# A change to a kernel

A Trainium2 kernel in raw Bass. Each change is traced through the code before it is run; then its result is given, and at the end why.

## The inputs

From the reference program:

~~~python
D_MODEL = 1024
BATCH = 1
SEQ = 512
DEPTH = 1
DEC_BATCH = 8
DEC_SEQ = 1
PAST_LEN = 4096
PAGE_SIZE = 128
HEAD_SIZE = 64
N_HEADS = D_MODEL // HEAD_SIZE
D_RWKV = N_HEADS * HEAD_SIZE
D_DECAY_LORA = 64
D_AAA_LORA = 64
D_GATE_LORA = 128
POOL_WINDOWS = (2, 4, 8, 16)
N_POOL_GROUPS = len(POOL_WINDOWS)
POOL_GROUP = D_MODEL // 8
D_POOL = N_POOL_GROUPS * POOL_GROUP
POOL_BUF = max(POOL_WINDOWS) - 1
D_FF = (D_MODEL * 11) // 4
CONV_W = 3
D_SHIFT = 3 * D_RWKV + D_DECAY_LORA + D_AAA_LORA + D_GATE_LORA
IN_COLS = D_SHIFT + D_POOL + 2 * D_MODEL
ALPHA = float((2 * DEPTH) ** 0.25)
BETA = float((8 * DEPTH) ** -0.25)
LN_EPS = 1e-5
GN_EPS = 64e-5
kernel_name = 'hybrid_pool_rwkv7_convffn_deepnorm_step'
~~~

The reference program's inputs, by name, type and shape:

~~~text
x_prompt: float32 [1, 512, 1024]
x_sample: float32 [8, 1, 1024]
state_shift: float32 [1, 8, 1024]
state_wkv: float32 [1, 8, 16, 64, 64]
state_pool: float32 [1, 8, 15, 512]
state_conv: float32 [1, 8, 2, 5632]
c_prompt: float32 [1, 1024]
c_sample: float32 [8, 1024]
ada_w: float32 [1, 1024, 6144]
ada_b: float32 [1, 6144]
w_in: float32 [1, 1024, 5888]
mu_shift: float32 [1, 3328]
decay_w0: float32 [1, 1024]
decay_up: float32 [1, 64, 1024]
aaa_a0: float32 [1, 1024]
aaa_up: float32 [1, 64, 1024]
gate_up: float32 [1, 128, 1024]
k_k: float32 [1, 1024]
k_a: float32 [1, 1024]
r_k: float32 [1, 16, 64]
gn_w: float32 [1, 1024]
gn_b: float32 [1, 1024]
w_branch_rwkv: float32 [1, 1024, 1024]
pool_w: float32 [1, 4, 128, 128]
pool_scale: float32 [1, 512]
w_branch_pool: float32 [1, 512, 1024]
w_out: float32 [1, 1024, 1024]
ln1_w: float32 [1, 1024]
ln1_b: float32 [1, 1024]
ffn_up: float32 [1, 1024, 5632]
conv_w: float32 [1, 3, 5632]
conv_b: float32 [1, 5632]
ffn_down: float32 [1, 2816, 1024]
ln2_w: float32 [1, 1024]
ln2_b: float32 [1, 1024]
~~~

## The kernel

This version passes the check below. Parts that the changes do not touch are left out, as marked.

~~~python
from contextlib import ExitStack
import concourse.bass as bass
import numpy as np
from concourse import mybir
F32 = mybir.dt.float32
F32R = mybir.dt.float32r
ALU = mybir.AluOpType
ACT = mybir.ActivationFunctionType
AX = mybir.AxisListType
P = 128
D = 1024
KT = D // P
T = 512
NS = 8
TN = T + NS
TC = TN + NS
HC = TC // 2
NMOD = 1 + NS
H = 16
HD = 64
C = 64
NJ = T // C
NPOOL = 4
PB = 15
FF = 2816
FT = FF // P
DSH = 3 * D + 256
ALPHA = 2.0 ** 0.25
LN_EPS = 1e-5
GN_EPS = 64e-5
DECAY = float(np.exp(-0.5))
LEVELS = 6
C_ID = 0
C_BO = 128
C_MI = 256
C_MS = 320
C_MN = 384
C_OFF = 448
C_I2 = C_OFF + 64 * LEVELS
C_SC = C_I2 + 64
C_IC = C_SC + T
C_EPS = C_IC + 16 * NPOOL
C_END = C_EPS + 2
# ... lines 44 to 65 left out
R_ML, R_PS = 80, 82
NPC = 10
Q_MU, Q_W0, Q_A0, Q_KK, Q_KA, Q_RK, Q_GW, Q_GB = 0, 3, 4, 5, 6, 7, 8, 9
B_LORA, B_RKV, B_POOL, B_BR, B_OUT, B_FF, B_DN = 0, 2, 26, 30, 62, 70, 114
ADA = 6 * KT
def rkv_slot(q):
    return (B_RKV + q) % 3
def pool_slot(q):
    return (B_POOL + q) % 3
def build(nc, i, o):
    es = ExitStack()
    with es:
        sems = {}
        def S(name):
            if name not in sems:
                sems[name] = es.enter_context(nc.semaphore(name))
            return sems[name]
        def sb(name, shape, dt=F32, ctx=es):
            return ctx.enter_context(nc.sbuf_tensor(name, shape, dt))
        def after(eng, name, n):
            if not isinstance(n, int) or n > 0:
                eng.wait_ge(S(name), n)
        def settle(eng):
            eng.sem_inc(S("settled"), 1)
        PJ = [es.enter_context(nc.psum_tensor(f"PJ{k}", [P, 2, 512], F32)) for k in range(2)]
        BB = es.enter_context(nc.psum_tensor("BB", [P, 4, 512], F32))
        B = [BB[:, k, :] for k in range(4)]
        CST = sb("CST", [P, C_END])
        PV = sb("PV", [P, 4, P])
        MOD = sb("MOD", [P, ADA, NMOD])
        Hh = sb("Hh", [P, KT, TC], F32R)
        Hl = sb("Hl", [P, KT, TC], F32R)
        RAW = sb("RAW", [P, 4, KT, P])
        Wh = sb("Wh", [P, 4, KT, P], F32R)
        Wl = sb("Wl", [P, 4, KT, P], F32R)
        SMP = sb("SMP", [P, KT, 6, NS])
        GS = sb("GS", [P, KT, NS])
        PLS = sb("PLS", [P, NPOOL, 16, NS])
        SCV = sb("SCV", [P, 2 * FT, NS, 2])
        UO = sb("UO", [P, 2 * FT, 2 + NS])
        G2 = sb("G2", [P, 2, NMOD])
        ACC = sb("ACC", [P, 4 * (2 + TN) + 4 * TN])
        YG = ACC[:, 0:KT * TN].rearrange("p (c t) -> p c t", c=KT)
        MO1 = YG
        FD = YG
        U = [[ACC[:, (2 * r + q) * (2 + TN):(2 * r + q + 1) * (2 + TN)] for q in range(2)] for r in range(2)]
        CV = [[ACC[:, 4 * (2 + TN) + (2 * r + q) * TN:4 * (2 + TN) + (2 * r + q + 1) * TN] for q in range(2)] for r in range(2)]
# ... lines 113 to 123 left out
        }
        def cols(w, e, k0=0, kn=KT):
            return wsrc[w][:, k0:k0 + kn, bass.ds(e * P, P)] if not isinstance(e, int) else wsrc[w][:, k0:k0 + kn, e * P:(e + 1) * P]
        BR_KN = (KT, KT, KT, NPOOL)
        DN_KN = (8, 8, FT - 16)
        def br_src(e, q):
            return (cols("in", 30 + e), cols("in", 38 + e), cols("rwkv", e), cols("pool", e, 0, NPOOL))[q]
        def ff_src(m, q):
            return cols("up", 2 * m + q // 2 + FT * (q % 2))
        def dn_src(e, q):
            return cols("down", e, 8 * q, DN_KN[q])
        pool_loads = [16 * n for n in (9, 10, 10, 10)]
        br_loads = [16 * n for n in (11, 11, 11, 1)]
        ff_loads = [n + 160 for n in br_loads]
        def w_load(sp, n, slot, src, kn=KT, ring=3):
            after(sp, "w_lo", n + 1 - ring)
            sp.dma_start(RAW[:, slot, 0:kn, :], src).then_inc(S(f"w_load{slot}"), 16)
        def kstep(pe, out, slot, kw, xh, xl, kx, first, last, nb=(HC, HC)):
            for w, x in ((Wh, xh), (Wh, xl), (Wl, xh)):
                c0 = 0
                for b in range(2):
                    mm = pe.matmul(out[:, b, 0:nb[b]], w[:, slot, kw, :], x[:, kx, c0:c0 + nb[b]],
                                   start=first and w is Wh and x is xh, stop=last and w is Wl)
                    c0 += nb[b]
            return mm
        with ExitStack() as sc:
            PR = sb("PR", [P, 4, P], ctx=sc)
            XT = sb("XT", [P, 5, D], ctx=sc)
            XN = XT
            CT0 = sb("CT0", [NMOD, D], ctx=sc)
            SH0 = sb("SH0", [NS, D], ctx=sc)
            CT = sb("CT", [P, KT, NMOD], ctx=sc)
            BST = sb("BST", [P, 2, 6], ctx=sc)
            MV = sb("MV", [P, 5, 2], ctx=sc)
            SD = sb("SD", [P, 5], ctx=sc)
            RS = sb("RS", [P, 5], ctx=sc)
            Hf = sb("Hf", [P, KT, TC], ctx=sc)
            SHO = sb("SHO", [NMOD, D], ctx=sc)
            SP0 = sb("SP0", [NS * PB, NPOOL * P], ctx=sc)
            SC0 = sb("SC0", [2 * NS, 2 * FF], ctx=sc)
            MR = SHO[:].rearrange("p (a b) -> p a b", a=2)
            AW = (RAW[:].rearrange("p a k d -> p (a k d)").rearrange("p (k d) -> p k d", k=KT),
                  ACC[:, 0:4 * KT * P].rearrange("p (k d) -> p k d", k=KT))
            def ada_src(q):
                return wsrc["ada"][:, :, bass.ds(q * 4 * P, 4 * P)]
            block = sc.enter_context(nc.Block())
            @block.sync
            def _(sp):
                sp.dma_start(CST[:], i["consts"]).then_inc(S("ld_cst"), 16)
                sp.dma_start(CT0[0:1, :], i["c_prompt"]).then_inc(S("ld_c"), 16)
                sp.dma_start(CT0[1:NMOD, :], i["c_sample"]).then_inc(S("ld_c"), 16)
# ... lines 175 to 214 left out
                def rows(q, b):
                    pe.wait_ge(S(f"ld_ada{b}"), (q - b) * 8 + 16)
                    after(pe, "mod_rows", q - 1)
                    settle(pe)
                    for k in range(KT):
                        mm = pe.matmul(B[2 + b][0:NMOD, :], CT[:, k, :], AW[b][:, k, :], start=k == 0, stop=k == KT - 1)
                    mm.then_inc(S("ada_used"), 1)
                def turn(q, b):
                    pe.wait_ge(S("mod_rows"), q + 1)
                    after(pe, "mod", q - 1)
                    settle(pe)
                    for s in range(4):
                        mm = pe.transpose(B[b][:, s * NMOD:(s + 1) * NMOD], MR[:, b, s * P:(s + 1) * P], ident[0:NMOD, 0:NMOD])
                    mm.then_inc(S("t_mod"), 1)
# ... lines 229 to 262 left out
            def _(act):
                act.wait_ge(S("t_c"), 1)
                act.activation(CT[:].rearrange("p a b -> p (a b)"), B[0][:, 0:KT * NMOD], ACT.Copy).then_inc(S("ct"), 1)
                def mod_rows(q, b):
                    act.wait_ge(S("ada_used"), q + 1)
                    after(act, "t_mod", q - 1)
                    act.activation(MR[:, b, :], B[2 + b][0:NMOD, :], ACT.Copy).then_inc(S("mod_rows"), 1)
                mod_rows(0, 0)
                mod_rows(1, 1)
                act.wait_ge(S("mv"), 5)
                act.activation(SD[:], MV[:, :, 1], ACT.Sqrt, bias=CST[:, C_EPS:C_EPS + 1]).then_inc(S("sd"), 1)
                with act.Fori(1, ADA // 8) as q2:
                    for b in range(2):
                        mod_rows(2 * q2 + b, b)
                act.wait_ge(S("mod1"), 2)
                for k in range(KT):
                    act.wait_ge(S("t_x"), k + 1)
                    act.activation(Hf[:, k, 0:T], B[k % 2], ACT.Identity, bias=MOD[:, k, 0:1],
                                   scale=MOD[:, KT + k, 0:1]).then_inc(S("hf"), 1)
                for k in range(KT):
                    act.wait_ge(S("hf"), KT + 1)
# ... lines 284 to 287 left out
            def _(dve):
# ... lines 289 to 304 left out
                dve.wait_ge(S("sd"), 1)
                dve.reciprocal(RS[:], SD[:]).then_inc(S("chain"), 1)
                dve.wait_ge(S("chain"), 8)
                for t in range(5):
# ... lines 309 to 311 left out
                with dve.Fori(0, ADA // 8) as q2:
                    for b in range(2):
                        dve.wait_ge(S("t_mod"), 2 * q2 + b + 1)
                        dve.tensor_tensor(MOD[:, bass.ds(8 * q2 + 4 * b, 4), :], B[b][:, 0:4 * NMOD].rearrange("p (a b) -> p a b", a=4),
                                          PV[:, 1, bass.ds(8 * q2 + 4 * b, 4)].unsqueeze(2).to_broadcast([P, 4, NMOD]), ALU.add).then_inc(S("mod"), 1)
                dve.wait_ge(S("mod"), ADA // 4)
                for a in (KT, 4 * KT):
# ... lines 319 to 337 left out
        HH = [slice(0, HD), slice(HD, P)]
        BKT_OF = {0: slice(1, 3), 1: slice(0, 2)}
        with ExitStack() as sc:
            WL = sb("WL", [P, P], ctx=sc)
            WG = sb("WG", [P, P], ctx=sc)
            TWA = sb("TWA", [P, TN], ctx=sc)
            SGL = sb("SGL", [P, TN], ctx=sc)
            A1 = sb("A1", [P, TC], ctx=sc)
            A2 = sb("A2", [P, 1 + TC], ctx=sc)
            PCT = sb("PCT", [P, NPC], ctx=sc)
            OM = sb("OM", [P, 5], ctx=sc)
            PCN = sb("PCN", [P, NPC], ctx=sc)
            XR = sb("XR", [P, TN], ctx=sc)
            XK = sb("XK", [P, TN], ctx=sc)
            VX = sb("VX", [P, C + TN], ctx=sc)
            SW = sb("SW", [P, TN], ctx=sc)
            AL = sb("AL", [P, TN], ctx=sc)
            G = sb("G", [P, TN], ctx=sc)
            LC = sb("LC", [P, T], ctx=sc)
            PP = sb("PP", [P, NJ, C + 1], ctx=sc)
            PI = sb("PI", [P, T], ctx=sc)
            KN = sb("KN", [P, TN], ctx=sc)
            KKN = sb("KKN", [P, TN], ctx=sc)
            SM = sb("SM", [P, TN], ctx=sc)
            K2 = sb("K2", [P, TN], ctx=sc)
            KB = sb("KB", [P, TN], ctx=sc)
            BV = sb("BV", [P, T], ctx=sc)
            AR = sb("AR", [P, 2, T], ctx=sc)
            BK = sb("BK", [P, NJ, 3, C], ctx=sc)
            RHO = sb("RHO", [P, T], ctx=sc)
            GH = sb("GH", [P, 2, NJ, C], ctx=sc)
            AN = sb("AN", [P, 2, NJ, C], ctx=sc)
            MT = sb("MT", [P, NJ, C], ctx=sc)
            MO = sb("MO", [P, 2, NJ, C], ctx=sc)
            TI = sb("TI", [P, NJ, C], ctx=sc)
            TT = sb("TT", [P, NJ, C], ctx=sc)
            XI = sb("XI", [P, NJ, C], ctx=sc)
            BT = sb("BT", [P, 2, NJ, C], ctx=sc)
            Z = sb("Z", [P, 2, NJ, C], ctx=sc)
            SV = sb("SV", [P, 2, NJ + 1, C], ctx=sc)
            RS1 = sb("RS1", [P, C], ctx=sc)
            YF = sb("YF", [P, T], ctx=sc)
            YQ = sb("YQ", [P, T], ctx=sc)
            WK = sb("WK", [C, 2, C], ctx=sc)
            I2 = CST[:, C_I2:C_I2 + C]
            block = sc.enter_context(nc.Block())
            def rows8(m):
                return m.unsqueeze(1).to_broadcast([P, NJ, C])
            def by8(m):
                return m[:, 0:T].rearrange("p (j t) -> p j t", j=NJ)
            TSTEPS = (1, 2, 1, 2, 1, 2, 1, 2, 1, 2, 1)
            @block.sync
            def _(sp):
                def block_in(n, slot, e):
                    if isinstance(n, int) and n < 3:
                        sp.dma_start(RAW[:, slot], cols("in", e)).then_inc(S(f"w_load{slot}"), 16)
                    else:
                        w_load(sp, n, slot, cols("in", e))
                def lora_up(c):
                    if not isinstance(c, int) or c > 0:
                        sp.wait_ge(S("mm_g"), c)
                    at = bass.ds(c * P, P)
                    sp.dma_start(WL[0:64, :], i["decay_up"][0][:, at]).then_inc(S("ld_up"), 16)
                    sp.dma_start(WL[64:P, :], i["aaa_up"][0][:, at]).then_inc(S("ld_up"), 16)
                    sp.dma_start(WG[:], i["gate_up"][0][:, at]).then_inc(S("ld_up"), 16)
                def wkv_out(c):
                    sp.wait_ge(S("wk"), c + 1)
                    sp.dma_start(o["wkv_p"][0, 0, bass.ds(2 * c, 2)].rearrange("h v k -> v h k"), WK[:]).then_inc(S("wk_out"), 16)
# ... lines 406 to 422 left out
            def _(pe):
                def project(n, slot, pj, k0, k1):
                    if k0 == 0:
                        pe.wait_ge(S("w_lo"), n + 1)
                    for k in range(k0, k1):
                        mm = kstep(pe, PJ[pj], slot, k, Hh, Hl, k, k == 0, k == KT - 1)
                    if k1 == KT:
                        mm.then_inc(S("prj"), 1)
# ... lines 431 to 444 left out
                def small(out, w, x, n, half):
                    for b in range(2):
                        mm = pe.matmul(out[:, b, 0:half], w, x[:, b * half:(b + 1) * half], start=True, stop=True)
                    return mm
                def tile(c, more):
# ... lines 450 to 459 left out
                    pe.wait_ge(S("kks"), c + 1)
                    small(PJ[0], bones, KN[:], P, 260).then_inc(S("mm_ss"), 1)
                    pe.wait_ge(S("gte"), c + 1)
                    pe.wait_ge(S("rk2"), c + 1)
# ... lines 464 to 534 left out
                    def outputs(j):
                        for h in range(2):
                            pe.matmul(B[2 + h][HH[h], j * C:(j + 1) * C], Z[:, h, j, :], GH[:, h, j, :], start=True, stop=False)
                        for h in range(2):
                            mm = pe.matmul(B[2 + h][HH[h], j * C:(j + 1) * C], SV[HH[h], h, j, :], RHO[HH[h], j * C:(j + 1) * C],
                                           start=False, stop=True)
                        return mm
# ... lines 542 to 573 left out
                    pe.wait_ge(S("yq"), c + 1)
                    small(PJ[1], bones, YQ[:], P, 256).then_inc(S("mm_var"), 1)
                for n in range(2):
                    project(n, n, n, 0, KT)
# ... lines 578 to 583 left out
            def _(act):
                def shift_in(n, pj, mu, om):
                    act.wait_ge(S("prj"), n + 1)
                    after(act, "xs", n)
                    act.activation(A1[:].rearrange("p (a b) -> p a b", a=2), PJ[pj][:, :, 0:HC], ACT.Copy, scale=om)
                    act.activation(A2[:, 1:1 + TC].rearrange("p (a b) -> p a b", a=2), PJ[pj][:, :, 0:HC], ACT.Copy,
                                   scale=mu).then_inc(S("prj_ev"), 1)
                def split(n, slot, loads):
                    act.wait_ge(S(f"w_load{slot}"), loads)
                    if not isinstance(n, int) or n >= 3:
                        act.wait_ge(S("prj"), n - 2)
                    act.activation(Wh[:, slot], RAW[:, slot], ACT.Copy).then_inc(S("w_hi"), 1)
                def loads(slot, c):
                    return 16 * ((1 if slot < 2 else 0) + c + 1)
                def tile(c, more):
                    two = lambda a: a.rearrange("p (a b) -> p a b", a=2)
                    act.wait_ge(S("mm_zw"), c + 1)
                    act.activation(two(SW[:]), PJ[1][:, :, 0:260], ACT.Sigmoid, bias=PCT[:, Q_W0:Q_W0 + 1]).then_inc(S("sigw"), 1)
                    act.wait_ge(S("mm_za"), c + 1)
                    act.activation(two(AL[:]), PJ[0][:, :, 0:260], ACT.Sigmoid, bias=PCT[:, Q_A0:Q_A0 + 1]).then_inc(S("alpha"), 1)
                    act.activation(KN[:], XK[:], ACT.Square, scale=PCT[:, Q_KK:Q_KK + 1]).then_inc(S("kks"), 1)
                    act.wait_ge(S("mm_g"), c + 1)
                    act.activation(two(G[:]), PJ[1][:, :, 0:260], ACT.Copy).then_inc(S("gte"), 1)
                    act.wait_ge(S("lc"), c + 1)
                    act.activation(PP[:, :, 1:C + 1], LC[:].rearrange("p (j t) -> p j t", j=NJ), ACT.Exp, scale=-DECAY)
                    act.activation(PI[:], LC[:], ACT.Exp, scale=DECAY).then_inc(S("pi"), 1)
                    act.activation(SMP[:, bass.ds(c, 1), 1, :].rearrange("p a b -> p (a b)"), SW[:, T:TN], ACT.Exp, scale=-DECAY)
                    act.wait_ge(S("ssm"), c + 1)
                    act.activation(KN[:], KN[:], ACT.Ln).then_inc(S("kn"), 1)
                    act.wait_ge(S("kn"), c + 1)
                    act.activation(KN[:], KN[:], ACT.Exp, scale=-0.5).then_inc(S("rn"), 1)
                    if more:
                        for q in range(3):
                            split(B_RKV + 3 * (c + 1) + q, rkv_slot(q), loads(rkv_slot(q), c + 1))
                    act.wait_ge(S("ar"), c + 1)
                    for h in range(2):
                        an = act.activation(AN[HH[h], h, :, :], AR[HH[h], 0, :].rearrange("p (j t) -> p j t", j=NJ), ACT.Copy)
                    an
                    act.wait_ge(S("t_v"), c + 1)
                    act.activation(Z[64:P, 0, :, :], B[0][64:P, :].rearrange("p (j t) -> p j t", j=NJ), ACT.Copy)
                    act.activation(SV[64:P, 0, 0:NJ, :], B[0][64:P, :].rearrange("p (j t) -> p j t", j=NJ), ACT.Copy).then_inc(S("v_ev"), 1)
                    act.wait_ge(S("t_bk"), c + 1)
                    act.activation(BT[:, 0, :, :], B[2].rearrange("p (j t) -> p j t", j=NJ), ACT.Copy).then_inc(S("bt_ev"), 1)
                    for lv in range(1, LEVELS):
                        if lv < LEVELS - 1:
                            act.wait_ge(S("mm_ti"), (LEVELS - 2) * c + lv)
                            act.activation(TI[:], B[1].rearrange("p (j t) -> p j t", j=NJ), ACT.Copy).then_inc(S("ti"), 1)
                        if lv == LEVELS - 2 and more:
                            shift_in(B_RKV + 3 * (c + 1), 0, PCN[:, 0:1], OM[:, 0:1])
                    for j in range(NJ):
                        act.wait_ge(S("mm_u"), NJ * c + j + 1)
                        act.activation(Z[HH[1], 1, j, :], B[1][HH[1], 2 * C:3 * C], ACT.Copy, scale=-1.0).then_inc(S("u1"), 1)
                        if j == 1 and more:
                            shift_in(B_RKV + 3 * (c + 1) + 1, 1, PCN[:, 1:2], OM[:, 1:2])
                    act.wait_ge(S("mm_y"), c + 1)
                    act.activation(YF[HH[0], :], B[2][HH[0], :], ACT.Copy).then_inc(S("yf"), 1)
                    act.wait_ge(S("t_wk"), c + 1)
                    after(act, "wk_out", 16 * c)
                    for h in range(2):
                        w = act.activation(WK[:, h, :], B[h][0:C, 0:C], ACT.Copy)
                    w.then_inc(S("wk"), 1)
                    if more:
                        shift_in(B_RKV + 3 * (c + 1) + 2, 0, PCN[:, 2:3], OM[:, 2:3])
                    act.wait_ge(S("yc"), c + 1)
                    act.activation(YQ[:], YF[:], ACT.Square).then_inc(S("yq"), 1)
                    act.wait_ge(S("mm_var"), c + 1)
                    act.activation(YQ[:].rearrange("p (a b) -> p a b", a=2), PJ[1][:, :, 0:256], ACT.Ln,
                                   bias=CST[:, C_EPS + 1:C_EPS + 2], scale=1.0 / HD).then_inc(S("gsd"), 1)
                    act.wait_ge(S("gsd"), c + 1)
                    act.activation(YQ[:], YQ[:], ACT.Exp, scale=-0.5).then_inc(S("grs"), 1)
                split(0, 0, 16)
                split(1, 1, 16)
                act.wait_ge(S("om_l"), 1)
                shift_in(0, 0, PV[:, 0, R_ML:R_ML + 1], OM[:, 3:4])
                split(2, 2, 16)
                act.wait_ge(S("xl"), 1)
                act.activation(TWA[0:64, :], SW[0:64, :], ACT.Tanh).then_inc(S("twa"), 1)
                shift_in(1, 1, PV[:, 0, R_ML + 1:R_ML + 2], OM[:, 4:5])
                act.wait_ge(S("xl"), 2)
                act.activation(SGL[:], AL[:], ACT.Sigmoid).then_inc(S("twa"), 1)
                split(3, 0, 32)
                split(4, 1, 32)
# ... lines 666 to 676 left out
            def _(dve):
                def lo(n, slot):
                    dve.wait_ge(S("w_hi"), n + 1)
                    dve.tensor_tensor(Wl[:, slot], RAW[:, slot], Wh[:, slot].bitcast(F32), ALU.subtract).then_inc(S("w_lo"), 1)
                def shift_add(n, out):
                    dve.wait_ge(S("prj_ev"), n + 1)
                    dve.tensor_tensor(out[:, 0:T], A1[:, 0:T], A2[:, 0:T], ALU.add)
                    return dve.tensor_tensor(out[:, T:TN], A1[:, T:TN], A2[:, 1 + TN:1 + TC], ALU.add)
                def params(c):
                    src = PV[:, 0, 0:NPC * KT].rearrange("p (q c) -> p q c", c=KT)[:, :, bass.ds(c, 1)].rearrange("p q c -> p (q c)")
                    dve.tensor_copy(PCN[:], src).then_inc(S("pcn"), 1)
                    dve.wait_ge(S("pcn"), c + 1)
                    dve.tensor_scalar(OM[:, 0:3], PCN[:, 0:3], -1.0, 1.0, ALU.mult, ALU.add).then_inc(S("om"), 1)
                def adopt(c):
                    dve.wait_ge(S("om"), c + 1)
                    dve.tensor_copy(PCT[:], PCN[:]).then_inc(S("pct"), 1)
                def tile(c, more):
                    dve.wait_ge(S("sigw"), c + 1)
                    dve.tensor_tensor_scan(LC[:], CST[:, C_SC:C_SC + T], SW[:, 0:T], 0.0, ALU.mult, ALU.add).then_inc(S("lc"), 1)
                    dve.wait_ge(S("alpha"), c + 1)
                    dve.wait_ge(S("pct"), c + 1)
# ... lines 698 to 701 left out
                    dve.scalar_tensor_tensor(SM[:], XR[:], PCT[:, Q_RK:Q_RK + 1], K2[:], ALU.mult, ALU.mult).then_inc(S("rk2"), 1)
                    dve.wait_ge(S("mm_ss"), c + 1)
                    dve.tensor_scalar(KN[:].rearrange("p (a b) -> p a b", a=2), PJ[0][:, :, 0:260], 1e-24, None, ALU.max).then_inc(S("ssm"), 1)
                    dve.wait_ge(S("mm_bo"), c + 1)
                    for b in range(2):
                        bv = dve.tensor_tensor(BV[:, 260 * b:min(260 * b + 260, T)], PJ[1][:, b, 0:min(260, T - 260 * b)],
                                               VX[:, C + 260 * b:C + min(260 * b + 260, T)], ALU.mult)
                    bv.then_inc(S("bv"), 1)
                    dve.wait_ge(S("pi"), c + 1)
                    dve.tensor_tensor(BK[:, :, 0, :], by8(K2), by8(PI), ALU.mult)
                    dve.tensor_tensor(AR[:, 1, :].rearrange("p (j t) -> p j t", j=NJ), XR[:, 0:T].rearrange("p (j t) -> p j t", j=NJ),
                                      PP[:, :, 1:C + 1], ALU.mult)
                    dve.wait_ge(S("rn"), c + 1)
                    dve.scalar_tensor_tensor(KKN[:], XK[:], PCT[:, Q_KK:Q_KK + 1], KN[:], ALU.mult, ALU.mult).then_inc(S("kkn"), 1)
                    dve.wait_ge(S("kkn"), c + 1)
                    dve.tensor_tensor(KB[:], KKN[:], AL[:], ALU.mult).then_inc(S("kb"), 1)
                    dve.tensor_tensor(AR[:, 0, :].rearrange("p (j t) -> p j t", j=NJ), KKN[:, 0:T].rearrange("p (j t) -> p j t", j=NJ),
                                      PP[:, :, 0:C], ALU.mult).then_inc(S("ar"), 1)
                    dve.wait_ge(S("kb"), c + 1)
                    dve.tensor_tensor(BK[:, :, 1, :], by8(KB), by8(PI), ALU.mult)
                    dve.tensor_tensor(BK[:, :, 2, :], by8(K2), by8(PI), ALU.mult).then_inc(S("kap"), 1)
                    if more:
                        params(c + 1)
                        for q in range(3):
                            lo(B_RKV + 3 * (c + 1) + q, rkv_slot(q))
                    for jj in range(2):
                        dve.wait_ge(S("gram"), 2 * c + jj + 1)
                        js = slice(4 * jj, 4 * jj + 4)
                        for h in range(2):
                            pr = B[2 * jj + h].rearrange("p (j t) -> p j t", j=4)
                            up, dn = HH[h], HH[1 - h]
                            m4 = lambda c0, r: CST[r, c0:c0 + C].unsqueeze(1).to_broadcast([r.stop - r.start, 4, C])
                            dve.tensor_tensor(GH[:, h, js, :], pr[:, :, C:P], m4(C_MI, slice(0, P)), ALU.mult)
                            dve.tensor_tensor(MT[up, js, :], pr[up, :, 0:C], m4(C_MN, up), ALU.mult)
# ... lines 736 to 762 left out
                            s = dve.scalar_tensor_tensor(SV[HH[h], h, j + 1, :], SV[HH[h], h, j, :], PP[HH[h], j, C:C + 1],
                                                         B[0][HH[h], C:2 * C], ALU.mult, ALU.add)
                        s.then_inc(S("s"), 1)
                        if j == 3 and more:
                            shift_add(B_RKV + 3 * (c + 1) + 1, XK).then_inc(S("xs"), 1)
                    dve.wait_ge(S("mm_y"), c + 1)
                    dve.tensor_copy(YF[HH[1], :], B[3][HH[1], :]).then_inc(S("yf"), 1)
                    if more:
                        shift_add(B_RKV + 3 * (c + 1) + 2, VX[:, C:C + TN]).then_inc(S("xs"), 1)
                    dve.wait_ge(S("mm_mu"), c + 1)
                    dve.scalar_tensor_tensor(YF[:].rearrange("p (a b) -> p a b", a=2), PJ[1][:, :, 0:256], -1.0 / HD,
                                             YF[:].rearrange("p (a b) -> p a b", a=2), ALU.mult, ALU.add).then_inc(S("yc"), 1)
                    dve.wait_ge(S("grs"), c + 1)
                    dve.tensor_tensor(YF[:], YF[:], YQ[:], ALU.mult).then_inc(S("y_chain"), 1)
                    dve.wait_ge(S("y_chain"), 3 * c + 1)
                    dve.tensor_scalar(YF[:], YF[:], PCT[:, Q_GW:Q_GW + 1], PCT[:, Q_GB:Q_GB + 1], ALU.mult, ALU.add).then_inc(S("y_chain"), 1)
                    dve.wait_ge(S("y_chain"), 3 * c + 2)
                    dve.tensor_tensor(YF[:], YF[:], BV[:], ALU.add).then_inc(S("y_chain"), 1)
                    dve.wait_ge(S("y_chain"), 3 * c + 3)
                    dve.tensor_tensor(YG[:, bass.ds(c, 1), 0:T].rearrange("p a b -> p (a b)"), YF[:], G[:, 0:T], ALU.mult)
                    if more:
                        adopt(c + 1)
                dve.memset(A2[:, 0:1], 0.0)
                dve.memset(VX[:, 0:C], 0.0)
                dve.memset(PP[:, :, 0:1], 1.0)
# ... lines 788 to 798 left out
                dve.wait_ge(S("xs"), 2)
                dve.memset(KN[:, 0:1], 0.0).then_inc(S("xl"), 1)
                lo(3, 0)
                lo(4, 1)
                for q, x in enumerate((XR, XK, VX[:, C:C + TN])):
                    shift_add(B_RKV + q, x).then_inc(S("xs"), 1)
                dve.wait_ge(S("xs"), 5)
                adopt(0)
                tile(0, True)
                with dve.Fori(1, KT - 1) as c:
                    tile(c, True)
                tile(KT - 1, False)
            @block.gpsimd
            def _(pool):
                def tile(c):
                    at = bass.ds(c, 1)
                    flat = lambda a: a.rearrange("p a b -> p (a b)")
                    pool.wait_ge(S("ar"), c + 1)
                    settle(pool)
                    pool.tensor_copy(RHO[:], AR[:, 1, :])
                    pool.wait_ge(S("gram"), 2 * c + 2)
                    for s in range(3):
                        e = pool.tensor_tensor(BK[:, :, s, :], BK[:, :, s, :],
                                               PP[:, :, C:C + 1].to_broadcast([P, NJ, C]), ALU.mult)
                    e.then_inc(S("bke"), 1)
                    pool.wait_ge(S("kb"), c + 1)
                    pool.wait_ge(S("gte"), c + 1)
                    settle(pool)
                    for q, x in ((0, XR[:, T:TN]), (2, K2[:, T:TN]), (3, VX[:, C + T:C + TN]), (4, KKN[:, T:TN]), (5, KB[:, T:TN])):
                        pool.tensor_copy(flat(SMP[:, at, q, :]), x)
                    pool.tensor_copy(flat(GS[:, at, :]), G[:, T:TN]).then_inc(S("smp"), 1)
                    pool.wait_ge(S("gram_ev"), 2 * c + 2)
                    for lv in range(LEVELS):
                        if lv > 1:
                            pool.wait_ge(S("mm_x"), LEVELS * c + lv - 1)
                        if lv == 2:
                            pool.wait_ge(S("tt_1"), c + 1)
                        m = pool.tensor_tensor(MO[:, lv % 2], MT[:], rows8(CST[:, C_OFF + C * lv:C_OFF + C * (lv + 1)]), ALU.mult)
                        m.then_inc(S("mo"), 1)
                        if lv == 0:
                            pool.wait_ge(S("mo"), LEVELS * c + 1)
                            pool.tensor_tensor(TT[:], MO[:, 0], rows8(I2), ALU.add).then_inc(S("tt_1"), 1)
                tile(0)
                with pool.Fori(1, KT) as c:
                    tile(c)
        sb_mx = es.enter_context(ExitStack())
        MXh = sb("MXh", [P, NPOOL, TN], F32R, ctx=sb_mx)
        MXl = sb("MXl", [P, NPOOL, TN], F32R, ctx=sb_mx)
        with ExitStack() as sc:
            S0 = sb("S0", [P, HD, HD], ctx=sc)
            TA = sb("TA", [P, HD, HD], ctx=sc)
            TB = sb("TB", [P, HD, HD], ctx=sc)
            VT = sb("VT", [6 * NS, KT, P], ctx=sc)
            VEC = sb("VEC", [P, 6, HD], ctx=sc)
            RKB = sb("RKB", [P, 3, HD], ctx=sc)
            SA = sb("SA", [P, HD], ctx=sc)
            YS = sb("YS", [P, HD], ctx=sc)
            YB = sb("YB", [P, HD], ctx=sc)
            BO = sb("BO", [P, 1], ctx=sc)
            BS = sb("BS", [P, 6], ctx=sc)
            MV2 = sb("MV2", [P, 2], ctx=sc)
            YT = VT[0:NS].rearrange("b c d -> b (c d)")
            PW = sb("PW", [P, NPOOL, P], ctx=sc)
            PN = sb("PN", [P, NPOOL, PB + TC], ctx=sc)
            WS = [sb(f"WS{k}", [P, PB + T], ctx=sc) for k in range(2)]
            DF = sb("DF", [P, TN], ctx=sc)
            PS8 = sb("PS8", [P, NS], ctx=sc)
            MF = sb("MF", [P, TN], ctx=sc)
            PO = sb("PO", [PB + NS, NPOOL * P], ctx=sc)
            block = sc.enter_context(nc.Block())
            VR, VW, VK, VV, VKK, VKB = range(6)
# ... lines 870 to 893 left out
            def mix(pe, g):
                pe.wait_ge(S("ld_pw"), 16)
                pe.wait_ge(S("df"), g + 1)
                after(pe, "mf", g)
                for b in range(2):
                    mm = pe.matmul(B[2 + b][:, 0:260], PW[:, g, :], DF[:, 260 * b:260 * b + 260], start=True, stop=True)
                mm.then_inc(S("mm_mix"), 1)
# ... lines 901 to 924 left out
            def mixed(act, g):
                act.wait_ge(S("mm_mix"), g + 1)
                after(act, "mxl", g)
                for b in range(2):
                    m = act.activation(MF[:, 260 * b:260 * b + 260], B[2 + b][:, 0:260], ACT.Copy, scale=PV[:, 0, R_PS + g:R_PS + g + 1])
                m.then_inc(S("mf"), 1)
                act.wait_ge(S("mf"), g + 1)
                act.activation(MXh[:, g, :], MF[:], ACT.Copy).then_inc(S("mxh"), 1)
            @block.scalar
            def _(act):
# ... lines 935 to 951 left out
                act.wait_ge(S("mv2"), 1)
                act.activation(BO[:], MV2[:, 1:2], ACT.Sqrt, bias=CST[:, C_EPS + 1:C_EPS + 2]).then_inc(S("sd2"), 1)
            def mix_lo(dve, g):
                dve.wait_ge(S("mxh"), g + 1)
                dve.tensor_tensor(MXl[:, g, :], MF[:], MXh[:, g, :].bitcast(F32), ALU.subtract).then_inc(S("mxl"), 1)
            @block.vector
            def _(dve):
# ... lines 959 to 967 left out
                for g in range(NPOOL):
                    dve.wait_ge(S("pn"), g + 1)
                    x, last = PN[:, g], 0
                    for lv in range(g + 1):
# ... lines 972 to 976 left out
                        x = y
                    dve.tensor_tensor(x[:, PB:PB + 16], x[:, PB:PB + 16], CST[:, C_IC + 16 * g:C_IC + 16 * g + 16], ALU.mult).then_inc(S("ws_"), 1)
                    dve.tensor_copy(PLS[:, g, PB, :], PN[:, g, PB + T:PB + TN]).then_inc(S("ws_"), 1)
                    steps += 2
# ... lines 981 to 1021 left out
                dve.wait_ge(S("sd2"), 1)
                dve.reciprocal(BO[:], BO[:]).then_inc(S("rs_"), 1)
                dve.wait_ge(S("rs_"), 12)
                dve.tensor_scalar(YS[:], YS[:], MV2[:, 0:1], BO[:], ALU.subtract, ALU.mult).then_inc(S("rs_"), 1)
# ... lines 1026 to 1033 left out
            @block.gpsimd
            def _(pool):
                pool.wait_ge(S("ld_vec"), 96)
                pool.tensor_tensor(TB[:], VEC[:, VV, :].unsqueeze(2).to_broadcast([P, HD, HD]),
                                   VEC[:, VK, :].unsqueeze(1).to_broadcast([P, HD, HD]), ALU.mult).then_inc(S("vk"), 1)
        with ExitStack() as sc:
            YGh = sb("YGh", [P, KT, TN], F32R, ctx=sc)
# ... lines 1041 to 1043 left out
            SGP = sb("SGP", [P, TN], ctx=sc)
            SGR = sb("SGR", [P, TN], ctx=sc)
# ... lines 1046 to 1052 left out
            def _(sp):
                with sp.Fori(1, KT) as e:
                    for q in range(4):
                        w_load(sp, B_BR + 4 * e + q, q, br_src(e, q), BR_KN[q], 4)
                for e in range(KT):
                    w_load(sp, B_OUT + e, e % 4, cols("out", e), ring=4)
                for q in range(4):
                    w_load(sp, B_FF + q, q, ff_src(0, q), ring=4)
            @block.tensor
            def _(pe):
                def tile(e):
                    for q, (x, pj) in enumerate((((Hh, Hl), 0), ((Hh, Hl), 1), ((YGh, YGl), 0), ((MXh, MXl), 1))):
                        pe.wait_ge(S("w_lo"), B_BR + 4 * e + q + 1)
                        if q < 2:
                            after(pe, ("m_r", "m_p")[q], e)
                        else:
                            pe.wait_ge(S(("sg_p", "sg_r")[q - 2]), e + 1)
                        if q == 2 and isinstance(e, int):
                            pe.wait_ge(S("ygl"), KT)
                        for k in range(BR_KN[q]):
                            mm = kstep(pe, PJ[pj], q, k, x[0], x[1], k, k == 0, k == BR_KN[q] - 1, nb)
                        mm.then_inc(S("prj"), 1)
# ... lines 1075 to 1086 left out
            def gated(act, e):
                act.wait_ge(S("prj"), B_OUT + e + 1)
                act.activation(MO1[:, e, 0:260], PJ[e % 2][:, 0, 0:260], ACT.Copy, scale=MOD[:, 2 * KT + e, 0:1])
                act.activation(MO1[:, e, 260:T], PJ[e % 2][:, 1, 0:T - 260], ACT.Copy, scale=MOD[:, 2 * KT + e, 0:1]).then_inc(S("mo1"), 1)
            @block.scalar
            def _(act):
                def split(n, slot, loads, kn=KT):
                    act.wait_ge(S(f"w_load{slot}"), loads)
                    act.wait_ge(S("prj"), n - 2)
                    act.activation(Wh[:, slot, 0:kn], RAW[:, slot, 0:kn], ACT.Copy).then_inc(S("w_hi"), 1)
                def tile(e):
                    for q in range(2, 4):
                        split(B_BR + 4 * e + q, q, br_loads[q] + 16 * e, BR_KN[q])
                        if q == 2:
                            act.wait_ge(S("prj"), B_BR + 4 * e + 1)
                            after(act, "m_p", e)
                            act.activation(two(SGP[:]), PJ[0][:, :, 0:260], ACT.Sigmoid).then_inc(S("sg_p"), 1)
                    act.wait_ge(S("prj"), B_BR + 4 * e + 2)
                    act.activation(two(SGR[:]), PJ[1][:, :, 0:260], ACT.Sigmoid).then_inc(S("sg_r"), 1)
                    for q in range(2):
                        split(B_BR + 4 * (e + 1) + q, q, br_loads[q] + 16 * (e + 1))
                    act.wait_ge(S("mg"), e + 1)
                    act.activation(dyn(MGh, e), M1[:], ACT.Copy).then_inc(S("mgh"), 1)
# ... lines 1110 to 1122 left out
            def gated_s(dve, e):
                dve.wait_ge(S("mo1"), e + 1)
                dve.tensor_tensor(MO1[:, e, T:TN], PJ[e % 2][:, 1, T - 260:260], MOD[:, 2 * KT + e, 1:NMOD], ALU.mult).then_inc(S("mo1_s"), 1)
            @block.vector
            def _(dve):
                def lo(n, slot, kn=KT):
                    dve.wait_ge(S("w_hi"), n + 1)
                    dve.tensor_tensor(Wl[:, slot, 0:kn], RAW[:, slot, 0:kn], Wh[:, slot, 0:kn].bitcast(F32), ALU.subtract).then_inc(S("w_lo"), 1)
                def tile(e):
                    for q in range(2, 4):
                        lo(B_BR + 4 * e + q, q, BR_KN[q])
                    for q in range(2):
                        lo(B_BR + 4 * (e + 1) + q, q)
                    dve.wait_ge(S("sg_r"), e + 1)
                    after(dve, "mgh", e)
                    dve.wait_ge(S("prj"), B_BR + 4 * e + 3)
                    dve.tensor_tensor(two(M1[:]), PJ[0][:, :, 0:260], two(SGR[:]), ALU.mult).then_inc(S("m_r"), 1)
                    dve.wait_ge(S("prj"), B_BR + 4 * e + 4)
                    dve.tensor_tensor(two(M2[:]), PJ[1][:, :, 0:260], two(SGP[:]), ALU.mult).then_inc(S("m_p"), 1)
                    dve.wait_ge(S("m_p"), e + 1)
                    dve.tensor_tensor(M1[:], M1[:], M2[:], ALU.add).then_inc(S("mg"), 1)
                    dve.wait_ge(S("mgh"), e + 1)
                    dve.tensor_tensor(dyn(MGl, e), M1[:], dyn(MGh, e).bitcast(F32), ALU.subtract).then_inc(S("mgl"), 1)
# ... lines 1146 to 1160 left out
        def residual_norm(stage, xsrc, delta, lnw, lnb, tail):
# ... lines 1162 to 1165 left out
            def wait(eng, name, n):
                eng.wait_ge(s(name), done.get(name, 0) + n)
            def behind(eng, name, n):
                if n > 0:
                    wait(eng, name, n)
            with ExitStack() as sc:
                XA = sb(f"XA{stage}", [P, 5, D], ctx=sc)
                LNP = sb(f"LNP{stage}", [P, 2, D], ctx=sc)
                ST = sb(f"ST{stage}", [P, 2, 6], ctx=sc)
                MV_ = sb(f"MV{stage}", [P, 2], ctx=sc)
                SD_ = sb(f"SD{stage}", [P, 1], ctx=sc)
                RS_ = sb(f"RS{stage}", [P, 1], ctx=sc)
                XN_ = sb(f"XN{stage}", [P, 5, D], ctx=sc) if tail == "h2" else None
                HF = sb(f"HF{stage}", [P, KT, TN], ctx=sc) if tail == "h2" else None
                CO = sb(f"CO{stage}", [2 + NS, 2 * FF], ctx=sc) if tail == "y" else None
# ... lines 1181 to 1183 left out
                def _(sp):
# ... lines 1185 to 1190 left out
                    for k, v in enumerate((lnw, lnb)):
                        sp.dma_start(LNP[:, k, :], i[v].to_broadcast([P, D])).then_inc(s("ld"), 16)
                    for t in range(5):
                        wait(sp, "x1", t + 1)
# ... lines 1195 to 1235 left out
                def _(act):
                    for t in range(5):
                        n = rows[t]
                        for r in range(2 if tail == "h2" else 1):
                            wait(act, "mv", (2 if tail == "h2" else 1) * t + r + 1)
                            act.activation(SD_[0:n, :], MV_[0:n, 1:2], ACT.Sqrt, bias=CST[0:n, C_EPS:C_EPS + 1]).then_inc(s("sd"), 1)
                    if tail == "h2":
                        for k in range(KT):
                            wait(act, "t_x", k + 1)
                            act.activation(HF[:, k, 0:T], B[k % 2][:], ACT.Identity, bias=MOD[:, 3 * KT + k, 0:1],
                                           scale=MOD[:, 4 * KT + k, 0:1]).then_inc(s("hf"), 1)
                        for k in range(KT):
                            wait(act, "hf", KT + 1)
# ... lines 1249 to 1256 left out
                    def chain(ins):
                        cnt["c"] += 1
                        ins.then_inc(s("chain"), 1)
                        wait(dve, "chain", cnt["c"])
                    def norm(out, x, n):
                        for b in range(2):
                            bs = dve.bn_stats(ST[0:n, b, :], x[:, b * 512:(b + 1) * 512])
                        chain(bs)
                        cnt["mv"] += 1
                        dve.bn_aggr(MV_[0:n, :], ST[0:n].rearrange("p a b -> p (a b)")).then_inc(s("mv"), 1)
                        wait(dve, "sd", cnt["mv"])
                        chain(dve.reciprocal(RS_[0:n, :], SD_[0:n, :]))
                        return dve.tensor_scalar(out, x, MV_[0:n, 0:1], RS_[0:n, :], ALU.subtract, ALU.mult)
# ... lines 1270 to 1291 left out
        X1D = nc.dram_tensor("x1_rows", (TN, D), F32, kind="Internal").ap()
        residual_norm("_1", (i["x_prompt"], i["x_sample"]), MO1, "ln1_w", "ln1_b", "h2")
        with ExitStack() as sc:
            SFh = sb("SFh", [P, FT, TN], F32R, ctx=sc)
            SFl = sb("SFl", [P, FT, TN], F32R, ctx=sc)
            SG = sb("SG", [P, TN], ctx=sc)
            CP = sb("CP", [P, 4, 2, 2], ctx=sc)
# ... lines 1299 to 1301 left out
            PQ = [PJ[0], PJ[1], BB[:, 0:2, :], BB[:, 2:4, :]]
            dyn = lambda a, e: a[:, bass.ds(e, 1), :].rearrange("p a b -> p (a b)")
            NM = FT // 2
            @block.sync
            def _(sp):
                with sp.Fori(1, NM) as m:
                    for q in range(4):
                        w_load(sp, B_FF + 4 * m + q, q, ff_src(m, q), ring=4)
                for q in range(3):
                    w_load(sp, B_DN + q, q, dn_src(0, q), DN_KN[q], 4)
                with sp.Fori(1, KT) as e:
                    for q in range(3):
                        w_load(sp, B_DN + 3 * e + q, q, dn_src(e, q), DN_KN[q])
            @block.tensor
            def _(pe):
                def pair(m):
                    for q in range(4):
                        pe.wait_ge(S("w_lo"), B_FF + 4 * m + q + 1)
                        after(pe, "u_ev", 4 * m + q - 3)
                        for k in range(KT):
                            mm = kstep(pe, PQ[q], q, k, Hh, Hl, k, k == 0, k == KT - 1, nb)
                        mm.then_inc(S("prj"), 1)
# ... lines 1324 to 1328 left out
                def down(e2):
                    for r in range(2):
                        after(pe, "fd_2", 2 * e2 + r - 1)
                        for q in range(3):
                            pe.wait_ge(S("w_lo"), B_DN + 6 * e2 + 3 * r + q + 1)
                            for k in range(DN_KN[q]):
                                mm = kstep(pe, PJ[r], q, k, SFh, SFl, 8 * q + k, q == 0 and k == 0, q == 2 and k == DN_KN[2] - 1, nb)
                            mm.then_inc(S("prj"), 1)
# ... lines 1337 to 1340 left out
            def _(act):
                def split(n, slot, loads, kn=KT):
                    act.wait_ge(S(f"w_load{slot}"), loads)
                    act.wait_ge(S("prj"), n - 2)
                    act.activation(Wh[:, slot, 0:kn], RAW[:, slot, 0:kn], ACT.Copy).then_inc(S("w_hi"), 1)
                def tile(m, r, more):
                    act.wait_ge(S("cp"), m + 1)
                    for hf in range(2):
                        q = 2 * r + hf
                        act.wait_ge(S("prj"), B_FF + 4 * m + q + 1)
                        after(act, "uo", 2 * m + r - 1)
                        after(act, "sfl", 2 * m + r - 1)
                        act.activation(two(U[r][hf][:, 2:2 + TN]), PQ[q][:, :, 0:260], ACT.Copy)
                        act.activation(two(CV[r][hf]), PQ[q][:, :, 0:260], ACT.Identity, bias=CP[:, 3, hf, r:r + 1],
                                       scale=CP[:, 2, hf, r:r + 1]).then_inc(S("u_ev"), 1)
                        if more:
                            split(B_FF + 4 * (m + 1) + q, q, ff_loads[q] + 16 * (m + 1))
                    act.wait_ge(S("cv"), 4 * (2 * m + r) + 2)
                    act.activation(SG[:], CV[r][1], ACT.Sigmoid).then_inc(S("sg"), 1)
                    act.wait_ge(S("sf"), 2 * m + r + 1)
                    act.activation(dyn(SFh, 2 * m + r), CV[r][0], ACT.Copy).then_inc(S("sfh"), 1)
# ... lines 1362 to 1372 left out
                def down(e2, first, last):
                    for r in range(2):
                        e = 2 * e2 + r
                        for q in range(3):
                            split(B_DN + 3 * e + q, q, ff_loads[q] + 16 * (NM + e), DN_KN[q])
                        if r == 1 or not first:
                            down_out(e - 1, 1 - r)
                    if last:
                        down_out(e, 1)
                def down_out(e, r):
                    act.wait_ge(S("prj"), B_DN + 3 * e + 3)
                    act.wait_ge(S("g2"), e + 1)
                    row = FD[:, bass.ds(e, 1), :].rearrange("p a b -> p (a b)")
                    act.activation(row[:, 0:260], PJ[r][:, 0, 0:260], ACT.Copy, scale=G2[:, r, 0:1])
                    act.activation(row[:, 260:T], PJ[r][:, 1, 0:T - 260], ACT.Copy, scale=G2[:, r, 0:1]).then_inc(S("fd_1"), 1)
                down(0, True, False)
                with act.Fori(1, KT // 2 - 1) as e2:
# ... lines 1390 to 1392 left out
            def _(dve):
                def lo(n, slot, kn=KT):
                    dve.wait_ge(S("w_hi"), n + 1)
                    dve.tensor_tensor(Wl[:, slot, 0:kn], RAW[:, slot, 0:kn], Wh[:, slot, 0:kn].bitcast(F32), ALU.subtract).then_inc(S("w_lo"), 1)
                def params(m):
                    after(dve, "u_ev", 4 * m)
                    halves = lambda a: a.rearrange("p (h f) -> p h f", h=2)[:, :, bass.ds(2 * m, 2)]
                    dve.tensor_copy(CP[:, 0], halves(PV[:, 2, 0:44]))
                    dve.tensor_copy(CP[:, 1], halves(PV[:, 2, 44:88]))
                    dve.tensor_copy(CP[:, 2], halves(PV[:, 3, 0:44]))
                    dve.tensor_copy(CP[:, 3], halves(PV[:, 1, ADA:ADA + 44])).then_inc(S("cp"), 1)
                def tile(m, r, more):
                    dve.wait_ge(S("cp"), m + 1)
                    for hf in (1, 0):
                        dve.wait_ge(S("u_ev"), 4 * m + 2 * r + 2)
                        cv, u = CV[r][hf], U[r][hf]
                        st = SCV[:, bass.ds(2 * m + r + FT * hf, 1)].rearrange("p a b t -> p (a b) t")
                        base = (2 * m + r) * 4 + 2 * (1 - hf)
                        for k in (1, 0):
                            w = CP[:, k, hf, r:r + 1]
                            dve.scalar_tensor_tensor(cv[:, 0:T], u[:, k:k + T], w, cv[:, 0:T], ALU.mult, ALU.add)
                            dve.scalar_tensor_tensor(cv[:, T:TN], st[:, :, k], w, cv[:, T:TN], ALU.mult, ALU.add).then_inc(S("cv"), 1)
                            dve.wait_ge(S("cv"), base + (1 - k) + 1)
                        if more:
                            lo(B_FF + 4 * (m + 1) + 2 * r + (1 - hf), 2 * r + (1 - hf))
                    dve.wait_ge(S("sg"), 2 * m + r + 1)
                    dve.tensor_tensor(CV[r][1], CV[r][1], SG[:], ALU.mult).then_inc(S("silu"), 1)
                    dve.wait_ge(S("silu"), 2 * m + r + 1)
                    dve.tensor_tensor(CV[r][0], CV[r][0], CV[r][1], ALU.mult).then_inc(S("sf"), 1)
                    dve.wait_ge(S("sfh"), 2 * m + r + 1)
                    dve.tensor_tensor(dyn(SFl, 2 * m + r), CV[r][0], dyn(SFh, 2 * m + r).bitcast(F32), ALU.subtract).then_inc(S("sfl"), 1)
# ... lines 1424 to 1438 left out
                def down(e2, first, last):
                    for r in range(2):
                        e = 2 * e2 + r
                        for q in range(3):
                            lo(B_DN + 3 * e + q, q, DN_KN[q])
                        if r == 1 or not first:
                            down_out(e - 1, 1 - r)
                        gate(e, r)
                    if last:
                        down_out(e, 1)
                def gate(e, r):
                    after(dve, "fd_2", e - 1)
                    dve.tensor_copy(G2[:, r:r + 1, :], MOD[:, bass.ds(e + 5 * KT, 1), :]).then_inc(S("g2"), 1)
                def down_out(e, r):
                    dve.wait_ge(S("fd_1"), e + 1)
                    dve.tensor_tensor(FD[:, bass.ds(e, 1), T:TN].rearrange("p a b -> p (a b)"), PJ[r][:, 1, T - 260:260],
                                      G2[:, r, 1:NMOD], ALU.mult).then_inc(S("fd_2"), 1)
# ... lines 1456 to 1460 left out
            @block.gpsimd
            def _(pool):
                def tile(m, r):
                    pool.wait_ge(S("u_ev"), 4 * m + 2 * r + 2)
                    pool.wait_ge(S("sf"), 2 * m + r + 1)
                    settle(pool)
                    for hf in range(2):
                        u = pool.tensor_copy(UO[:, bass.ds(2 * m + r + FT * hf, 1), :].rearrange("p a b -> p (a b)"), U[r][hf][:, T:2 + TN])
                    u.then_inc(S("uo"), 1)
                with pool.Fori(0, NM) as m:
                    for r in range(2):
                        tile(m, r)
        residual_norm("_2", (X1D[0:T, :], X1D[T:TN, :]), FD, "ln2_w", "ln2_b", "y")
NAMES = ['x_prompt', 'x_sample', 'state_shift', 'state_wkv', 'state_pool', 'state_conv', 'c_prompt', 'c_sample',
# ... lines 1475 to 1477 left out
OUTS = {
# ... lines 1479 to 1482 left out
def kernel(**inputs):
# ... lines 1484 to 1489 left out
    for name in NAMES + ['consts']:
        a = shape_constants() if name == 'consts' else _np.ascontiguousarray(inputs[name])
        arrays[f"in_{name}_dram"] = a
        ins[name] = nc.dram_tensor(f"in_{name}_dram", a.shape, _mybir.dt.from_np(a.dtype), kind="ExternalInput").ap()
    for name, shape in OUTS.items():
        outs[name] = nc.dram_tensor(f"out_{name}_dram", shape, F32, kind="ExternalOutput").ap()
# ... lines 1496 to 1499 left out
~~~

## The check

Each version is built for the chip and then run in the instruction-level simulator with its race detector on. The run must end, and the outputs must be finite and agree with the reference within bounds. A version can fail by a data race, a semaphore race, a deadlock, NaN or inf, wrong values, a read of memory that it has not written, or a refusal by the build. The simulator fills memory that was never written with NaN and refuses most reads of bytes that still belong to an earlier tile. The race detector takes semaphore waits and drains, with what follows from them, as order. Queue order serves between TensorE's matmuls and transposes, except in the row-tile case below; on another engine it does not order a compute instruction's write after an earlier compute instruction's read, whatever the distance. It also counts as data races, when nothing orders them, two engines on one PSUM bank and 32-partition quadrant, reads included; two matmuls from different row tiles of one tiling mode into one bank and quadrant; and two Pool instructions in which different Q7 cores both read or both write the same 16 partitions, the cores being counted from each operand's start partition. A wait on an engine's compute instruction covers its earlier compute instructions. Most reads of SBUF or PSUM bytes last written under another tensor's name are refused, padding included.

## Change 1, to the kernel above

~~~diff
--- before.py
+++ after.py
@@ -608,10 +608,6 @@
                     act.activation(PP[:, :, 1:C + 1], LC[:].rearrange("p (j t) -> p j t", j=NJ), ACT.Exp, scale=-DECAY)
                     act.activation(PI[:], LC[:], ACT.Exp, scale=DECAY).then_inc(S("pi"), 1)
                     act.activation(SMP[:, bass.ds(c, 1), 1, :].rearrange("p a b -> p (a b)"), SW[:, T:TN], ACT.Exp, scale=-DECAY)
-                    act.wait_ge(S("ssm"), c + 1)
-                    act.activation(KN[:], KN[:], ACT.Ln).then_inc(S("kn"), 1)
-                    act.wait_ge(S("kn"), c + 1)
-                    act.activation(KN[:], KN[:], ACT.Exp, scale=-0.5).then_inc(S("rn"), 1)
                     if more:
                         for q in range(3):
                             split(B_RKV + 3 * (c + 1) + q, rkv_slot(q), loads(rkv_slot(q), c + 1))
@@ -813,6 +809,9 @@
                 def tile(c):
                     at = bass.ds(c, 1)
                     flat = lambda a: a.rearrange("p a b -> p (a b)")
+                    pool.wait_ge(S("ssm"), c + 1)
+                    settle(pool)
+                    pool.tensor_tensor(KN[:], KN[:], CST[:, C_EPS:C_EPS+1].to_broadcast([P, TN]), ALU.pow).then_inc(S("rn"), 1)
                     pool.wait_ge(S("ar"), c + 1)
                     settle(pool)
                     pool.tensor_copy(RHO[:], AR[:, 1, :])
~~~

### Trace

1. The diff, hunk by hunk.
   - Hunk 1, ScalarE `tile`: removes the wait on `ssm`, the in-place `Ln` on `KN` with its `kn` increment, the wait on `kn`, and the in-place `Exp` with scale -0.5 that incremented `rn`.
   - Hunk 2, Pool `tile`: at its head adds a wait on `ssm` at c+1, a `settle`, and `tensor_tensor(KN, KN, CST[:, C_EPS:C_EPS+1] broadcast to [P, TN], ALU.pow)` incrementing `rn`. No PSUM bank, slot or new allocation is involved.

2. ScalarE after the removal. After `pi` and the `SMP` row 1 write it goes to the three `split` calls. Could these now overwrite `Wh` too early? Each holds `act.wait_ge(S("prj"), n - 2)`, so TensorE has finished block n-3; the load wait also follows `w_lo` for that slot, through `after(sp, "w_lo", n + 1 - ring)`. The order never came from `ssm`. No remaining printed line waits on `kn`.

3. Ordering on `KN`. ScalarE writes the square (`kks`), TensorE reads it (`mm_ss`), and VectorE writes `tensor_scalar(KN..., PJ[0]..., 1e-24, None, ALU.max)` after `dve.wait_ge(S("mm_ss"), c + 1)`, giving `ssm`. Pool waits for `ssm` = c+1, raises to the power, and gives `rn`. VectorE waits for `rn` = c+1 before `KKN`. For c=0, 3 and 7 the counts are 1, 4 and 8, with one increment per tile. The next tile's square on ScalarE: is it after Pool's write and VectorE's read? ScalarE has waited `ar` = c+1, which VectorE raises after `kkn`, which follows `rn`. The chain is complete.

4. Could the wait at Pool's head deadlock? At c=0, `ssm` needs `mm_ss`, which needs `kks`; none needs Pool. The VectorE instructions before `ssm` use ScalarE and TensorE results. At c=3 Pool must first leave tile 2, whose last waits are `mm_x` and `tt_1` of tile 2; tile 3's `ssm` is not needed for them. At c=7 the same holds: `ssm` = 8 is raised before VectorE stops at `rn` = 8, so Pool can answer. `ar` comes only after `rn`, and Pool raises `rn` before waiting on `ar`. There is no cycle.

5. Operand legality. `KN` and `CST` are SBUF tensors, so the Trainium skill's ban on GpSimd in PSUM does not bite. All three operands start at partition 0, so each Q7 core keeps its own 16 partitions, and the preceding Pool instructions write other tensors. The two SBUF float inputs have shape [128, 520]. Broadcast inputs to Pool `tensor_tensor` already occur, as in `rows8(I2)`. The Trainium skill does not say whether GpSimd takes `pow`; no printed line refuses it.

6. Written bytes. `CST` is loaded whole under `ld_cst` in the first block and is read by Pool here at `C_OFF`. `KN` has all 520 columns written: `PJ[0][:, :, 0:260]` over two halves. Nothing unwritten is read.

7. The value. What exponent stands at `C_EPS`? The block has two columns, `C_END = C_EPS + 2`. `shape_constants` is left out, but the uses fix the role: `activation(SD[:], MV[:, :, 1], ACT.Sqrt, bias=CST[:, C_EPS:C_EPS + 1])` adds it to the layer-norm variance, and `C_EPS + 1` is added to the group variance. With `LN_EPS = 1e-5`, that column has to be about 1e-5, since the passing version uses it as that bias, and the diff alters no constant.
   The removed pair formed exp(-0.5 ln s) = s^-0.5. The new line forms s^0.00001. For s = 16 the old value is 0.25 and the new one 1.00003; for s = 1e-24 it is about 0.9994. The factor is practically 1 everywhere.

8. Where that goes. `KKN` = `XK` times the kk parameter times `KN`, now left unnormalized. It feeds `KB`, `AR[:, 0]`, `BK[:, :, 1]` and `SMP` rows 4 and 5, hence the prompt recurrence, `wkv_p` and the sample state. The power itself is finite, as s is at least 1e-24. Could the recurrence overflow? A squared head norm well above 2 can make the update expand over 512 steps, so inf is possible; the printed lines do not give the input scale or the decay. The sample part takes one step and would simply be finite and wrong.

9. Weighing. Ordering, semaphores, memory and progress hold on the printed lines. The certain fault is the exponent: 1e-5 where -0.5 is needed, so the key normalization is lost in all eight tiles. Wrong finite values are the forecast; overflow in the prompt recurrence is the main alternative, and a build refusal of `pow` on Pool is a smaller one.

Verdict before the run: it gives wrong values (chance of passing: 2 in 100).

### Result

The version produced NaN or inf.

~~~text
NonfiniteError: BB has 7 nan elements, 0.01068115234375%
~~~

## Trying a fix

Step 7 found it: the Pool `pow` takes its exponent from `C_EPS`, where -0.5 is needed. Step 8 named inf as a possible end of the unnormalized recurrence; the message shows 7 nan elements in `BB`, the PSUM tensor which that recurrence uses. The exponent itself has to be supplied.

~~~diff
--- before.py
+++ after.py
@@ -812,5 +812,5 @@
                     pool.wait_ge(S("ssm"), c + 1)
                     settle(pool)
-                    pool.tensor_tensor(KN[:], KN[:], CST[:, C_EPS:C_EPS+1].to_broadcast([P, TN]), ALU.pow).then_inc(S("rn"), 1)
+                    pool.tensor_scalar(KN[:], KN[:], -0.5, None, ALU.pow).then_inc(S("rn"), 1)
                     pool.wait_ge(S("ar"), c + 1)
                     settle(pool)
~~~

The immediate -0.5 makes Pool form s^-0.5, what the removed `Ln` and `Exp` gave, and the floor of 1e-24 keeps it finite. The waits on `ssm` and `rn` and their counts stay, and no space is added. The remaining risks are a refusal of `pow` in a Pool `tensor_scalar`, which no printed line uses, and a race behind a left-out line that leaned on `kn`. Both look small against a clear arithmetic fault. Chance of passing: 88 in 100.

The patched version was refused by the build.

~~~text
AssertionError: tensor_scalar on nc.gpsimd: op0=pow and op1=bypass must each be one of bypass, add, subtract, mult, max, min, is_equal, is_gt, is_ge, is_le, is_lt, the Pool engine's TENSOR_SCALAR op set (neuron-cc: NCC_IXCG966 "Instruction engine check failed (Pool)"; a bit-vector op pair is a Vector-engine-only form there, NCC_IBIR766). not_equal and the bit-vector ops run on nc.vector.tensor_scalar; divide, pow, mod and abs_max on neither engine's tensor_scalar
  line 1495, in kernel: build(nc, ins, outs)
  line 807, in build: @block.gpsimd
  line 840, in _: tile(0)
  line 814, in tile: pool.tensor_scalar(KN[:], KN[:], -0.5, None, ALU.pow).then_inc(S("rn"), 1)
~~~

### A second try, on top of the first

The run shows that the first try's patch fell short: the build stopped before any value was computed. The message names `tensor_scalar on nc.gpsimd` with `op0=pow` and lists the ops that Pool's form takes; `pow` is not among them, and on neither engine's `tensor_scalar` is it allowed. The call is the patched line, reached from `tile(0)`. The change's own `tensor_tensor` with `ALU.pow` was built and ran, so that form is open to Pool, but it needs its exponent in memory, and no printed constant column is -0.5. A repair has to supply a written [P, 1] operand of -0.5 and order its writing before the first read. A `memset` on Pool before `tile(0)`, with one wait, does this. Its semaphore can be `kn`, whose only printed uses change 1 removed.

~~~diff
--- before.py
+++ after.py
@@ -380,4 +380,5 @@
             YQ = sb("YQ", [P, T], ctx=sc)
             WK = sb("WK", [C, 2, C], ctx=sc)
+            NHF = sb("NHF", [P, 1], ctx=sc)
             I2 = CST[:, C_I2:C_I2 + C]
             block = sc.enter_context(nc.Block())
@@ -812,5 +813,5 @@
                     pool.wait_ge(S("ssm"), c + 1)
                     settle(pool)
-                    pool.tensor_scalar(KN[:], KN[:], -0.5, None, ALU.pow).then_inc(S("rn"), 1)
+                    pool.tensor_tensor(KN[:], KN[:], NHF[:].to_broadcast([P, TN]), ALU.pow).then_inc(S("rn"), 1)
                     pool.wait_ge(S("ar"), c + 1)
                     settle(pool)
@@ -838,4 +839,6 @@
                             pool.wait_ge(S("mo"), LEVELS * c + 1)
                             pool.tensor_tensor(TT[:], MO[:, 0], rows8(I2), ALU.add).then_inc(S("tt_1"), 1)
+                pool.memset(NHF[:], -0.5).then_inc(S("kn"), 1)
+                pool.wait_ge(S("kn"), 1)
                 tile(0)
                 with pool.Fori(1, KT) as c:
~~~

The op form is the one that the build took for change 1, and the exponent is now -0.5 in all eight tiles. `NHF` is written once, ahead of the wait, and only read afterwards. It adds 4 bytes per partition before padding; the printed tensors of this block come to about 209,000 bytes of roughly 213,000, so it should fit. What remains is a race or another user of `kn` in left-out lines, which looks unlikely. Chance of passing: 88 in 100.

The patched version passed the check.

The run confirms that an exponent of -0.5 cures the fault (the patched version was not run on a chip), and the power stays on Pool as change 1 wanted. The second try's "no printed constant column is -0.5" guesses, since `shape_constants` is left out. Its "has to supply a written [P, 1] operand" holds only for `pow` on Pool: the kernel's `Ln` and `Exp` need none. That no left-out line uses `kn` was also a guess.

## Why change 1 failed

A constant column serves by its value: `C_EPS` is the variance epsilon, about 1e-5 by `LN_EPS`, and s to that power is practically 1. Before the change, `scale=-0.5` in the `Exp` carried the exponent in the instruction itself. With large unnormalized keys the state can expand past fp32 to inf, and inf minus inf or zero times inf gives NaN. The message names `BB` but not the instruction that made the NaN, so this path to it is inferred. The lost normalization is arithmetic in the code, so a chip would compute wrong results too (not run).

The trace in hindsight. Step 7 found the cause, and step 8 rightly named inf as possible; step 9 ranked the outcomes wrongly. Step 8 left "Could the recurrence overflow?" open because, it said, the printed lines give neither the input scale nor the decay. The second half is too strong: the exact decay is not printed, but `SW` is a sigmoid, so `DECAY` with `ACT.Exp, scale=-DECAY` bounds it. Step 9 then put finite values first without a count of the growth.

The printed constants allow one. fp32 ends near 2^128, so over `T = 512` steps a net growth of about 2^0.25, or 1.19 per step, suffices; within a chunk of `C = 64` it takes about 4. The decay never falls below exp(-0.6065), about 0.545, so it need not cancel a large squared norm of a 64-wide head. That does not prove NaN without the inputs, but it shows how little growth is needed.

Step 5's open question on `pow` has two answers. The build took it in Pool's `tensor_tensor`, in change 1 and in the patched version, and refused it in Pool's `tensor_scalar`. Acceptance of an op in one instruction form does not carry over to another.

To carry over. When a change removes the normalization of a vector that drives a repeated update, compute the growth per step that overflows fp32 over the printed step count before forecasting merely wrong finite values. Also check that a constant column used as an exponent holds that exponent and not an epsilon, and that the op is allowed in the very instruction form used.
